# A change to a kernel

A Trainium2 kernel in Tile. Each change is traced through the code before it is run; then its result is given, and at the end why.

## The inputs

From the reference program:

~~~python
D_MODEL = 1024
BATCH = 1
SEQ = 256
DEPTH = 2
N_EVEN = (DEPTH + 1) // 2
N_ODD = DEPTH // 2
EPS = 1e-6
GDN_HEADS = D_MODEL // 256
GDN_DK = 128
GDN_DV = 128
GDN_CONV = 4
GDN_CHUNK = 64
SB_HEADS = D_MODEL // 128
SB_DH = 64
SB_BLOCK = 128
RET_HEADS = D_MODEL // 256
RET_DK = 256
RET_DV = 512
RET_CHUNK = 128
ROPE_BASE = 10000.0
FFN_HIDDEN = ((8 * D_MODEL // 3 + 255) // 256) * 256
GDN_QK = GDN_HEADS * GDN_DK
GDN_VW = GDN_HEADS * GDN_DV
SB_W = SB_HEADS * SB_DH
HYB_SPLITS = (GDN_QK, GDN_QK, GDN_VW, GDN_VW, GDN_HEADS, GDN_HEADS, SB_W, SB_W, SB_W)
HYB_IN = sum(HYB_SPLITS)
CONV_CH = 2 * GDN_QK + GDN_VW
MIX_W = GDN_VW + SB_W
RET_QK = RET_HEADS * RET_DK
RET_VW = RET_HEADS * RET_DV
RET_SPLITS = (RET_QK, RET_QK, RET_VW, RET_VW)
RET_IN = sum(RET_SPLITS)
MIX_WIDTH = D_MODEL
LRU_WIDTH = MIX_WIDTH // 2
LRU_BLOCKS = 8
LRU_BLOCK_DIM = LRU_WIDTH // LRU_BLOCKS
CONV_WIDTH = 4
LRU_C = 8.0
N_HEADS = 8
HEAD_DIM = (MIX_WIDTH - LRU_WIDTH) // N_HEADS
def setup_inputs(seed=0):
    out = dict(first_inputs(seed))
    for name, value in second_inputs(seed + 1).items():
        if name != "x":
            out[name + "_2"] = value
    return out
def setup_inputs(seed=0):
    import zlib
    import numpy as np
    out = dict(_drawn_inputs(seed))
    spreads = {}
    factors = {'sb_q_norm': 4.908,
     'sb_k_norm': 5.047,
     'lru_ba_2': 24.877,
     'lru_bx_2': 8.0,
     'cmp_pos_k_2': 33.556,
     'cmpk_b1_2': 50.342,
     'cmpk_b2_2': 64.0,
     'cmp_pos_v_2': 4.536,
     'cmpv_b1_2': 6.725,
     'cmpv_b2_2': 4.46,
     'gn_lru_g_2': 5.456,
     'gn_nsa_g_2': 5.116}
    for name, (base, spread) in spreads.items():
        noise = np.random.default_rng([zlib.crc32(name.encode()), seed]).standard_normal(out[name].shape)
        drawn = base * np.exp(spread * noise) if base else spread * noise
        out[name] = __import__('jax').numpy.asarray(drawn.astype(out[name].dtype))
    for name, factor in factors.items():
        out[name] = (out[name] * factor).astype(out[name].dtype)
    return out
~~~

## The kernel

This version passes the check below. Parts that the changes do not touch are left out, as marked.

~~~python
import numpy as np
import contextlib
import concourse.bass as bass
import concourse.tile as tile
from concourse import mybir
D, T, HID, NE = 1024, 256, 2816, 22
PAR = []
for _l in range(2):
    PAR += [(f"ada_b{_l}", 48), (f"nm{_l}", 8), (f"nf{_l}", 8)]
PAR += [("hconv", 48), ("sbq", 1), ("sbk", 1)]
for _l in range(2):
    PAR += [(f"bin{_l}", 16), (f"cw{_l}", 16), (f"cb{_l}", 4), (f"ba{_l}", 4), (f"bx{_l}", 4),
            (f"lam{_l}", 4), (f"gl{_l}", 4), (f"gn{_l}", 4), (f"posk{_l}", 32), (f"posv{_l}", 32),
            (f"l1g{_l}", 8), (f"l1b{_l}", 8), (f"l2g{_l}", 8), (f"l2b{_l}", 8),
            (f"kb2{_l}", 1), (f"kw2{_l}", 64), (f"vw2{_l}", 64)]
ROW = [("alog", 4), ("dtb", 4), ("gnorm", 128)]
for _l in range(2):
    ROW += [(f"bvs{_l}", 128), (f"bvw{_l}", 128), (f"bg{_l}", 24), (f"vb2{_l}", 128),
            (f"kb1{_l}", 64), (f"vb1{_l}", 64)]
def _offsets(table):
    out, o = {}, 0
    for n, w in table:
        out[n] = (o, w)
        o += w
    return out, o
PAR_AT, NPAR = _offsets(PAR)
ROW_AT, NROW = _offsets(ROW)
def columns(v):
    return np.asarray(v).reshape(-1, 128).T
def fm_units(w):
    n = w.shape[1] // 128
    return w.reshape(8, 128, n, 128).transpose(2, 1, 0, 3).reshape(n, 128, 1024)
def tm_units(w, cols):
    kc = 1024 // cols
    n = w.shape[1] // cols
    return w.reshape(8 // kc, kc, 128, n, cols).transpose(3, 0, 2, 1, 4).reshape(n * 8 // kc, 128, 1024)
def _nsa_order():
    idx = []
    for c in range(4):
        idx += list(range(64 * c, 64 * c + 64)) + list(range(256 + 64 * c, 256 + 64 * c + 64))
    return np.array(idx)
def constants():
# ... lines 43 to 45 left out
    C = {}
# ... lines 47 to 56 left out
    G = {}
# ... lines 58 to 70 left out
    R = {}
# ... lines 72 to 85 left out
    N = {}
# ... lines 87 to 102 left out
def _const_arrays():
    arrs, at = {}, {}
    for name, parts in constants().items():
        o, cols = {}, 0
        for n, a in parts.items():
            o[n] = (cols, a.shape[1])
            cols += a.shape[1]
        arrs[name] = np.concatenate([np.asarray(a, np.float32) for a in parts.values()], axis=1)
        at[name] = o
    return arrs, at
def pack(I):
    I = {k: np.asarray(v) for k, v in I.items()}
    A, _ = _const_arrays()
# ... lines 116 to 204 left out
AF = mybir.ActivationFunctionType
ALU = mybir.AluOpType
PSUM = bass.MemoryType.PSUM
DRAM = bass.MemoryType.DRAM
ALPHA = 4.0 ** 0.25
GATE_UNIT = 2.0 ** 15
RAWS, BIGS = 3, 2
ALL_STAGES = ("hyb", "ffn0", "ret", "ffn1", "mix0", "peer0", "mix1", "peer1")
def weave(main, *others):
    for _ in main:
        for o in others:
            next(o, None)
    for o in others:
        for _ in o:
            pass
def twice(steps):
    for _ in steps:
        next(steps, None)
        yield
class Body:
    def __init__(self, tc, I, out, stages=ALL_STAGES):
        self.tc, self.nc, self.I, self.out, self.stages = tc, tc.nc, I, out, stages
        self.at = _const_arrays()[1]
    def par(self, name):
        o, w = PAR_AT[name]
        return self.PAR[:, o:o + w]
    def row(self, name):
        o, w = ROW_AT[name]
        return self.ROW[:, o:o + w]
    def con(self, name, t=None, table="k_base"):
        o, w = self.at[table][name]
        return (self.BASE if t is None else t)[:, o:o + w]
    def load_const(self, pool, table, after=None):
        a = self.I[table]
        t = pool.tile([128, a.shape[1]], F32, name=table)
        self.load(t, a, after)
        return t
    def load(self, t, a, after=None):
        if after is None:
            self.nc.scalar.dma_start(t, a)
        else:
            with self.tc.issue_after(after.ins):
                self.nc.sync.dma_start(t, a)
    def ps(self, shape, tag="r", dt=F32):
        return (self.PA if tag == "a" else self.PR).tile(shape, dt, name="ps_" + tag, tag=tag)
    def load2(self, ap, pool=None):
        t = (pool or self.RAW).tile([128, 2, 1024], F32, name="raw", tag="raw")
        self.last_load = self.nc.sync.dma_start(t, ap.rearrange("u p f -> p u f"))
        return t
    def load_pair(self, ap, pool=None, t=None):
        if t is None:
            t = (pool or self.RAW).tile([128, 2, 1024], F32, name="raw", tag="raw")
        self.last_load = self.nc.sync.dma_start(t.rearrange("p u f -> p (u f)"), ap)
        return t
    def split(self, src, n=1024, pool=None, tag="w"):
        hi = self.HL.tile([128, 1024], F32R, name="whi", tag="whi")
        lo = self.HL.tile([128, 1024], F32R, name="wlo", tag="wlo")
        with self.behind("act"):
            self.last_hi = self.nc.scalar.activation(hi[:, :n], src, AF.Copy)
        with self.behind("dve"):
            self.last_split = self.nc.vector.tensor_sub(lo[:, :n], src, hi[:, :n].bitcast(F32))
        return hi, lo
    def behind(self, engine):
        n, ins = self.fence[engine]
        self.fence[engine] = (n - 1, ins)
        return self.tc.issue_after(ins) if 0 <= n < self.FENCED else contextlib.nullcontext()
    def units(self, ap, n):
        for i in range(0, n, 2):
            t = self.load2(ap[i:i + 2])
            for j in range(2):
                yield self.split(t[:, j, :])
    def fm_product(self, out, unit):
        nc = self.nc
        whi, wlo = unit
        for k in range(8):
            a, b = whi[:, k * 128:(k + 1) * 128], wlo[:, k * 128:(k + 1) * 128]
            nc.tensor.matmul(out, a, self.hhi[:, k, :], start=(k == 0), stop=False)
            nc.tensor.matmul(out, a, self.hlo[:, k, :], start=False, stop=False)
            nc.tensor.matmul(out, b, self.hhi[:, k, :], start=False, stop=(k == 7))
# ... lines 284 to 296 left out
    def narrow(self, W, w, n):
        nc = self.nc
        hi = W.tile([128, 8 * n], F32R, name="nhi", bufs=1)
        lo = W.tile([128, 8 * n], F32R, name="nlo", bufs=1)
# ... lines 301 to 308 left out
        t = W.tile([n, 256], F32, name="narrow")
# ... lines 310 to 314 left out
        yield out
    def out_product(self, outs, unit, ahi, alo, first, last, tis=(0, 1), halves=(0, 1)):
        nc = self.nc
        whi, wlo = unit
        for ti in tis:
            xh, xl = ahi[:, ti * 128:(ti + 1) * 128], alo[:, ti * 128:(ti + 1) * 128]
            for half in halves:
                s = slice(half * 512, half * 512 + 512)
                nc.tensor.matmul(outs[ti][half], xh, whi[:, s], start=first, stop=False)
                nc.tensor.matmul(outs[ti][half], xh, wlo[:, s], start=False, stop=False)
            for half in halves:
                s = slice(half * 512, half * 512 + 512)
                nc.tensor.matmul(outs[ti][half], xl, whi[:, s], start=False, stop=last)
    def out_tail(self, acc, tail):
        for ti in range(2):
            for half in range(2):
                for i, (unit, ahi, alo) in enumerate(tail):
                    self.out_product(acc, unit, ahi, alo, False, i == len(tail) - 1, tis=(ti,), halves=(half,))
    def acc4(self):
        return [[self.ps([128, 512], "a") for _ in range(2)] for _ in range(2)]
    def rsqrt(self, pool, src, n, scale, eps, name):
        nc = self.nc
        r = pool.tile([128, n], F32, name=name)
        nc.vector.tensor_scalar(r, src, scale, eps, op0=ALU.mult, op1=ALU.add)
        nc.gpsimd.tensor_tensor(r, r, self.con("mhalf")[:, 0:1].to_broadcast([128, n]), op=ALU.pow)
        return r
    def rsqrt2(self, pool, halves, eps, name):
        nc = self.nc
        r = pool.tile([128, 1], F32, name=name)
        nc.vector.tensor_scalar(r, halves[:, 0:1], halves[:, 1:2], eps, op0=ALU.add, op1=ALU.add)
        nc.gpsimd.tensor_tensor(r, r, self.con("mhalf"), op=ALU.pow)
        return r
    def to_fm(self, src, nk, hi, lo, scale=None, bias=None, first=0, diag=None, fence=True, full=None):
        nc = self.nc
        p4 = {}
        for k in range(0, nk, 2):
# ... lines 351 to 359 left out
            pv = p4[k].rearrange("p a b c -> p a (b c)")
            d = slice(first + k, first + k + 2)
            if scale is None:
                act = nc.scalar.activation(hi[:, d, :], pv, AF.Copy)
                dve = nc.vector.tensor_sub(lo[:, d, :], pv, hi[:, d, :].bitcast(F32))
            else:
                f = self.WK.tile([128, 2, 256], F32, name="fmf", tag="fmf") if full is None else full[:, d, :]
# ... lines 367 to 374 left out
    def new_m(self):
        m = self.HT.tile([128, 2, 8, 256], F32R, name="mm", tag="hh")
        self.mhi, self.mlo = m[:, 0], m[:, 1]
    def new_h(self):
        self.hh = self.HT.tile([128, 2, 8, 256], F32R, name="hh", tag="hh")
        self.hhi, self.hlo = self.hh[:, 0], self.hh[:, 1]
    def x_to_h(self, full=None):
        self.new_h()
        if self.pending is None:
            self.to_fm(lambda ti, k: self.X[:, ti, k * 128:(k + 1) * 128], 8, self.hhi, self.hlo)
        else:
            z, g, b, diag, _ = self.pending
            self.to_fm(lambda ti, k: z[:, ti, k * 128:(k + 1) * 128], 8, self.hhi, self.hlo, scale=g, bias=b, diag=diag,
                       full=full)
    def x_norm(self, acc=None, gt=None, norm=True):
        nc = self.nc
        P = self.WK
        self.rms = []
        for ti in range(2):
            ss = P.tile([128, 2], F32, name="nss", tag="nss")
            for half in range(2):
                s = slice(half * 512, half * 512 + 512)
                x = self.X[:, ti, s]
                t = P.tile([128, 512], F32, name="gres", tag="gres")
# ... lines 399 to 403 left out
            if norm:
                r = self.rsqrt2(P, ss, 1e-6, "nrs")
                d = P.tile([128, 128], F32, name="nrd", tag=f"nrd{ti}", bufs=1)
                nc.vector.tensor_scalar(d, self.ident, r[:, 0:1], None, op0=ALU.mult)
                self.rms.append(d)
    def mod_norm(self, gain, sc, sh):
        nc = self.nc
        g = self.WK.tile([128, 8], F32, name="gsc", tag="gsc")
        for k in range(0, 8, 2):
            nc.vector.scalar_tensor_tensor(g[:, k:k + 2], sc[:, k:k + 2], 1.0, gain[:, k:k + 2], op0=ALU.add, op1=ALU.mult)
        if not self.rms:
            self.x_norm()
        self.new_h()
        self.to_fm(lambda ti, k: self.X[:, ti, k * 128:(k + 1) * 128], 8, self.hhi, self.hlo, scale=g, bias=sh,
                   diag=self.rms)
        self.rms = []
    def ada_steps(self, l, groups, paired=False, pool=None):
        nc = self.nc
        mod = self.mod.setdefault(l, {})
        for i in groups:
            mod[i] = self.MOD.tile([128, 8], F32, name=f"mod{l}_{i}")
        order = [(i, c) for c in range(0, 8, 2) for i in groups] if paired else [(i, c) for i in groups for c in range(0, 8, 2)]
        for i, c in order:
            m, j = mod[i], i * 8 + c
            t2 = self.load2(self.I["ada"][l, j:j + 2]) if pool is None else None
            for q in range(2):
                if pool is None:
                    t = t2[:, q, :]
                else:
                    t = pool.tile([128, 1024], F32, name="adr", bufs=3)
# ... lines 434 to 438 left out
    def gate_row(self, l, i):
        nc = self.nc
        t = self.GT.tile([128, 1024], F32, name="gt", tag="gt")
        for half in range(2):
            p = self.ps([128, 4, 128])
            for k in range(4):
                c = half * 4 + k
                nc.tensor.matmul(p[:, k, :], self.mod[l][i][:, c:c + 1].to_broadcast([128, 128]), self.ident,
                                 start=True, stop=True)
            nc.scalar.activation(t[:, half * 512:half * 512 + 512], p.rearrange("p a b -> p (a b)"), AF.Copy)
        return t
    def out_all(self, acc, ap, hi, lo, n, first=0):
        U = {}
        order = [(first + i) % n for i in range(n)]
        for i, c in enumerate(order):
            if c not in U:
# ... lines 455 to 462 left out
    def hyb(self):
        nc, tc, I = self.nc, self.tc, self.I
        m = self.mod[0]
        self.mod_norm(self.par("nm0"), m[1], m[0])
        with tc.tile_pool(name="hy", bufs=1) as P, tc.tile_pool(name="hw", bufs=2) as W:
            K = P.tile([128, I["k_hyb"].shape[1]], F32, name="k_hyb")
            con = lambda n: self.con(n, K, "k_hyb")
            one = self.con("one")
            ab = P.tile([128, 64], F32, name="hab")
            kq = P.tile([128, 4, 2, 256], F32, name="kq")
            cvT = P.tile([128, 4, 256], F32, name="cvT")
            sqk = P.tile([128, 2, 4, 256], F32, name="sqk")
            sv = P.tile([128, 2, 512], F32, name="sv")
            sg = P.tile([128, 2, 512], F32, name="sg")
            qbd = P.tile([128, 4, 2, 256], F32, name="qbd")
            hc = P.tile([128, 48], F32, name="hch")
            nc.vector.tensor_scalar(hc, self.par("hconv"), 0.5, None, op0=ALU.mult)
            U = self.units(I["hyb_fm"], 20)
            def conv(p, ch, dst):
                xb = W.tile([128, 260], F32, name="xb")
                nc.vector.memset(xb[:, 0:4], 0.0)
                nc.scalar.activation(xb[:, 4:260], p, AF.Copy)
                w = hc[:, ch * 4:ch * 4 + 4]
                acc = W.tile([128, 256], F32, name="cacc")
                nc.scalar.activation(acc, xb[:, 1:257], AF.Copy, scale=w[:, 0:1])
                for j in range(1, 4):
                    nc.vector.scalar_tensor_tensor(acc, xb[:, 1 + j:257 + j], w[:, j:j + 1], acc,
                                                   op0=ALU.mult, op1=ALU.add)
                nc.scalar.activation(xb[:, 4:260], acc, AF.Tanh)
                nc.vector.scalar_tensor_tensor(dst, xb[:, 4:260], 1.0, acc, op0=ALU.add, op1=ALU.mult)
            def squares(ss, src, cols, n):
                s = W.tile([128, 256], F32, name="sqr")
                nc.scalar.activation(s, src, AF.Square)
                def sums():
                    for ti in range(2):
                        nc.tensor.matmul(ss[:, ti, cols:cols + n], s[:, ti * 128:(ti + 1) * 128],
                                         one if n == 1 else self.con("ind2"), start=True, stop=True)
                return sums
# ... lines 501 to 524 left out
            shi = P.tile([128, 4, 256], F32R, name="shi")
            slo = P.tile([128, 4, 256], F32R, name="slo")
            gn2 = P.tile([128, 128], F32, name="gn2")
            nc.vector.tensor_scalar(gn2, self.row("gnorm"), 0.5, None, op0=ALU.mult)
            def others():
# ... lines 530 to 539 left out
                V = self.units(I["hyb_tm"], 8)
# ... lines 541 to 551 left out
                gq8 = P.tile([128, 1], F32, name="gq8")
                nc.vector.tensor_scalar(gq8, self.par("sbq"), 0.125, None, op0=ALU.mult)
                nc.gpsimd.memset(qbd, 0.0)
                for i in range(8):
                    rx = W.tile([128, 2, 2, 64], F32, name="rsx")
# ... lines 557 to 590 left out
            O, vb0 = [], []
            weave(self.gdn(P, W, con, gates, norms, kq, cvT, ready, O, vb0), others(), self.ada_steps(0, (2, 4, 3)))
            gt = self.gate_row(0, 2)
            self.new_m()
# ... lines 595 to 598 left out
            lo = [mlo[:, c, :] for c in range(4)] + [slo[:, c, :] for c in range(4)]
            self.out_all(acc, I["hyb_out"], hi, lo, 8, first=4)
            self.x_norm(acc, gt)
    def gdn_gates(self, P, pab):
        nc = self.nc
        xx = P.tile([128, 2, 4], F32, name="gx")
        nc.vector.tensor_add(xx, pab[:, :, 0:4], self.row("dtb")[:, None, :].to_broadcast([128, 2, 4]))
        ax = P.tile([128, 2, 4], F32, name="gax")
        nc.scalar.activation(ax, xx, AF.Abs)
        nc.scalar.activation(ax, ax, AF.Exp, scale=-1.0)
        ea = P.tile([128, 4], F32, name="gea")
        nc.scalar.activation(ea, self.row("alog"), AF.Exp)
        beta = P.tile([128, 2, 4], F32, name="gbeta")
# ... lines 612 to 616 left out
        g = P.tile([128, 2, 4], F32, name="gg")
# ... lines 618 to 623 left out
        gc = P.tile([128, 2, 2, 4], F32, name="gc")
        nc.vector.tensor_copy(gc.rearrange("p a b c -> p a (b c)"), p)
        gcum, gtot = gc[:, 0], gc[:, 1]
        egc = P.tile([128, 2, 4], F32, name="egc")
        nc.scalar.activation(egc, gcum, AF.Exp)
        kd = P.tile([128, 4], F32, name="kdc")
# ... lines 630 to 632 left out
    def gdn_norms(self, P, ss):
        nc = self.nc
        r1 = self.rsqrt(P, ss.rearrange("p a b -> p (a b)"), 16, 1.0, 1e-6, "gr1").rearrange("p (a b) -> p a b", a=2)
        rk2 = P.tile([128, 2, 4], F32, name="gr2")
        nc.vector.tensor_mul(rk2, r1[:, :, 0:4], r1[:, :, 0:4])
        nc.vector.tensor_scalar(r1[:, :, 4:8], r1[:, :, 4:8], 128.0 ** -0.5, None, op0=ALU.mult)
        return r1, rk2
    def gdn(self, P, W, con, gates, norms, kq, cvT, ready, O, vb0):
# ... lines 641 to 644 left out
        br2 = P.tile([128, 2, 4], F32, name="gbr2")
        nc.vector.tensor_mul(br2, beta, rk2)
        bv = P.tile([128, 2, 4], F32, name="gbv")
        nc.vector.tensor_mul(bv, beta, r1[:, :, 0:4])
        bg = P.tile([128, 4], F32, name="gbg")
        nc.vector.tensor_mul(bg, egc[:, 1], br2[:, 1])
        D, LT, AT, X, XT, vb = [], [], [], [], [], []
        for n in range(2):
# ... lines 653 to 656 left out
            Dc = P.tile([128, 4, 128], F32, name=f"Dc{n}")
            Ds = P.tile([128, 4, 128], F32, name=f"Ds{n}")
# ... lines 659 to 679 left out
            x = P.tile([128, 4, 128], F32, name=f"X{n}")
            xt = P.tile([128, 4, 128], F32, name=f"XT{n}")
# ... lines 682 to 691 left out
        for n in range(2):
# ... lines 693 to 695 left out
            k = P.tile([128, 4, 128], F32, name=f"ktok{n}")
# ... lines 697 to 701 left out
        for lev in range(1, 7):
# ... lines 703 to 705 left out
            for n in range(2):
# ... lines 707 to 709 left out
                z = W.tile([128, 4, 64], F32, name=f"Z{n}")
# ... lines 711 to 722 left out
        for n in range(2):
            t = slice(n * 128, n * 128 + 128)
            v = P.tile([128, 4, 128], F32, name=f"vb{n}")
# ... lines 726 to 731 left out
        U = []
# ... lines 733 to 740 left out
        o = P.tile([128, 2, 4, 128], F32, name="go")
# ... lines 742 to 772 left out
    def gdn_out(self, P, o, r1, sq, sg, mhi, mlo):
        nc = self.nc
        so = P.tile([128, 2, 4], F32, name="goss")
# ... lines 776 to 790 left out
    def stick(self, P, W, con, sqk, qbd, sv, mhi, mlo):
        nc = self.nc
        for b in range(2):
            z = P.tile([128, 2, 768], F32, name="sbz")
            e = P.tile([128, 2, 768], F32, name="sbe")
# ... lines 796 to 842 left out
    def ffn(self, l, ada=()):
        nc, I = self.nc, self.I
        m = self.mod[l]
        self.mod_norm(self.par(f"nf{l}"), m[4], m[3])
        with self.tc.tile_pool(name="ff", bufs=2) as W:
            self.ffn_loop(l, self.ada_list(ada, W), W)
    def ada_list(self, ada, pool):
        for l, groups in ada:
            yield from self.ada_steps(l, groups, pool=pool)
    def ffn_loop(self, l, extra, W):
        nc, I = self.nc, self.I
# ... lines 854 to 857 left out
        for j in range(23):
            if j < 22:
# ... lines 860 to 865 left out
                a = W.tile([128, 256], F32, name="fa")
                nc.scalar.activation(a, p[:, 0, :], AF.Silu)
                nc.vector.tensor_mul(a, a, p[:, 1, :])
                ahi = W.tile([128, 256], F32R, name="fah", bufs=3)
                alo = W.tile([128, 256], F32R, name="fal", bufs=3)
# ... lines 871 to 887 left out
    def ret(self, ada=()):
        nc, tc, I = self.nc, self.tc, self.I
        m = self.mod[1]
        self.mod_norm(self.par("nm1"), m[1], m[0])
        with tc.tile_pool(name="re", bufs=1) as P, tc.tile_pool(name="rw", bufs=2) as W:
            K = self.load_const(P, "k_ret")
# ... lines 894 to 896 left out
            U = self.units(I["ret_fm"], 16)
            V = self.units(I["ret_tm"], 32)
            PT = P.tile([128, 4, 384], F32, name="rPT")
            extra = self.ada_list(ada, W)
            for h in range(4):
                qk = []
                for z in range(2):
# ... lines 904 to 906 left out
                    tc_ = W.tile([128, 2, 256], F32, name="rtc", bufs=1)
                    ts_ = W.tile([128, 2, 256], F32, name="rts", bufs=1)
                    nc.vector.tensor_mul(tc_, p, cosb)
                    nc.vector.tensor_mul(ts_, p, sinb)
                    r = W.tile([128, 2, 256], F32, name=f"rq{z}")
# ... lines 912 to 923 left out
            o = P.tile([128, 2, 4, 512], F32, name="ro")
            ss = P.tile([128, 2, 4], F32, name="rss")
            for h in range(4):
# ... lines 927 to 929 left out
                v = W.tile([128, 2, 512], F32, name="rv")
# ... lines 931 to 939 left out
                for ti in range(2):
                    next(extra, None)
                    d = W.tile([128, 512], F32, name="rdump", tag="rsil")
# ... lines 943 to 945 left out
            ohi = P.tile([128, 16, 256], F32R, name="rohi")
            olo = P.tile([128, 16, 256], F32R, name="rolo")
            for h in range(4):
# ... lines 949 to 951 left out
                for ti in range(2):
                    s = W.tile([128, 512], F32, name="rsil", tag="rsil")
                    nc.scalar.activation(s, outs[ti], AF.Silu)
                    nc.vector.scalar_tensor_tensor(o[:, ti, h, :], o[:, ti, h, :], r[:, ti * 4 + h:ti * 4 + h + 1], s,
                                                   op0=ALU.mult, op1=ALU.mult)
                self.to_fm(lambda ti, k, h=h: o[:, ti, h, k * 128:(k + 1) * 128], 4, ohi, olo, first=4 * h, fence=False)
            for _ in extra:
                pass
# ... lines 960 to 963 left out
    def mix(self, l):
        nc, tc, I = self.nc, self.tc, self.I
        self.x_to_h()
        par = lambda n: self.par(f"{n}{l}")
        with tc.tile_pool(name="mx", bufs=1) as P, tc.tile_pool(name="mw", bufs=2) as W:
            K = self.load_const(P, "k_nsa")
            con = lambda n: self.con(n, K, "k_nsa")
            U = self.units(I["sec_fm"][l], 16)
            bias = par("bin")
            w1 = P.tile([128, 2, 2048], F32, name="cw1", tag="cw1")
# ... lines 974 to 976 left out
            bd = P.tile([128, 4, 2, 128], F32, name="lbd")
            nc.sync.dma_start(bd.rearrange("p a b c -> p (a b c)"), I["sec_bd"][l])
            gw = P.tile([128, 192], F32, name="sgw")
            nc.sync.dma_start(gw, I["sec_g"][l])
            kbd = P.tile([128, 2, 2, 256], F32, name="kbd")
            nc.gpsimd.memset(kbd, 0.0)
            kv = P.tile([128, 2, 256], F32, name="skv", tag="skv")
# ... lines 984 to 994 left out
            q = P.tile([128, 4, 256], F32, name="snq")
            for i in range(4):
# ... lines 997 to 999 left out
                if i == 0:
                    pg = next(pg)
                    gts = P.tile([128, 2, 24], F32, name="sgts")
# ... lines 1003 to 1007 left out
            distr = P.tile([128, 2, 448], F32R, name="distr")
            slope = P.tile([128, 4, 128], F32R, name="slope")
# ... lines 1010 to 1018 left out
            vs = P.tile([128, 2, 256], F32, name="svs")
            o0 = ROW_AT[f"bvs{l}"][0]
            for ti in range(2):
                nc.vector.tensor_add(vs[:, ti, :], outs[ti], self.ROW[:, o0:o0 + 256])
            self.settle()
            yf = P.tile([128, 8, 256], F32, name="yf")
            weave(self.nsa(P, W, q, kbd, vs, kcb, vcb, gts, distr, slope, yf),
# ... lines 1026 to 1029 left out
            zz = P.tile([128, 2, 2048], F32, name="mz", tag="cw1")
            z = zz[:, 0, :].rearrange("p (a b) -> p a b", a=2)
            zs = P.tile([128, 2, 2], F32, name="mzs")
            for part in (0, 1):
                for i in range(4 * part, 4 * part + 4):
                    s = W.tile([128, 256], F32, name="ysq", tag="lr")
# ... lines 1036 to 1061 left out
    def layer_norm(self, z, zs, l, which, ti, half):
        nc, P = self.nc, self.WK
        if ti == half == 0:
            zn = self.BIG.tile([128, 2, 1024], F32, name="zn", tag="big")
# ... lines 1066 to 1073 left out
        d = P.tile([128, 128], F32, name="nrd", tag=f"nrd{ti}", bufs=1)
# ... lines 1075 to 1077 left out
    def ln_stats(self, z, zs, ti, half, dump):
        nc, P = self.nc, self.WK
        s = slice(half * 512, half * 512 + 512)
        if half == 0:
            self.lnm = P.tile([128, 4], F32, name="lnm", tag="lnm")
            self.lnv = P.tile([128, 2], F32, name="lnv", tag="lnv")
# ... lines 1084 to 1092 left out
        r = P.tile([128, 1], F32, name="lnr", tag="lnr")
# ... lines 1094 to 1097 left out
    def ln_rows(self, l, which):
        G = self.BIG.tile([128, 2, 1024], F32, name="lngb", tag="big")
        for i in range(2):
            self.load(G[:, i, :], self.I["lnrow"][l, 2 * which + i:2 * which + i + 1, :].to_broadcast([128, 1024]),
                      self.last_load)
        return G
    def finish(self, z, zs, l, which, ti, half):
# ... lines 1105 to 1112 left out
        G = self.last_rows
        y = self.BIG.tile([128, 2, 1024], F32, name="zn", tag="big")
# ... lines 1115 to 1122 left out
    def settle(self):
        if self.pending is None:
            return
        nc = self.nc
        z, rs = self.pending[0], self.pending[4]
        l, which = self.pend_rows
        G = self.ln_rows(l, which)
        with self.tc.issue_after(self.last_split.ins):
            for ti in range(2):
                nc.vector.scalar_tensor_tensor(self.X[:, ti, :], z[:, ti, :], rs[ti], G[:, 0, :], op0=ALU.mult, op1=ALU.mult)
                nc.vector.tensor_add(self.X[:, ti, :], self.X[:, ti, :], G[:, 1, :])
        self.pending = None
    def compress(self, l, P, W, kv, w1):
        nc = self.nc
        par = lambda n: self.par(f"{n}{l}")
        kcb = P.tile([128, 2, 32], F32, name="kcb")
        vcb = P.tile([64, 128], F32, name="vcb")
        nc.gpsimd.memset(kcb, 0.0)
        nc.gpsimd.memset(vcb, 0.0)
        for z, (pos, b1, w2) in enumerate((("posk", "kb1", "kw2"), ("posv", "vb1", "vw2"))):
            kp = W.tile([128, 32, 30], F32, name="kpos", bufs=1)
# ... lines 1144 to 1152 left out
            hid = W.tile([32, 64], F32, name="chid")
            nc.vector.tensor_add(hid[0:30, :], p[0:30, :], self.row(f"{b1}{l}")[0:30, :])
            x, y = hid[0:30, :], W.tile([32, 64], F32, name="chy")[0:30, :]
# ... lines 1156 to 1162 left out
            hT = W.tile([64, 32], F32, name="chT")
# ... lines 1164 to 1176 left out
    def lru_columns(self, l):
        nc = self.nc
        lam = self.par(f"lam{l}")
        s4 = self.S4[:, l]
        ab = s4[:, 1]
        nc.scalar.activation(ab, lam, AF.Abs)
        nc.scalar.activation(ab, ab, AF.Exp, scale=-1.0)
        nc.scalar.activation(ab, ab, AF.Ln, bias=self.con("one"))
        nc.vector.tensor_scalar(s4[:, 0], lam, -1.0, 0.0, op0=ALU.mult, op1=ALU.max)
        nc.vector.tensor_add(s4[:, 0], s4[:, 0], ab)
        nc.vector.tensor_scalar(s4[:, 0], s4[:, 0], 4.0, None, op0=ALU.mult)
        nc.vector.tensor_scalar(s4[:, 1], s4[:, 0], -1.0, None, op0=ALU.mult)
    def lru(self, l, P, W, U, bias, bd, yf):
# ... lines 1190 to 1192 left out
        bh = P.tile([128, 2, 4], F32, name="lbh")
        nc.vector.tensor_scalar(bh[:, 0], par("ba"), 0.5, None, op0=ALU.mult)
        nc.vector.tensor_scalar(bh[:, 1], par("bx"), 0.5, None, op0=ALU.mult)
        xb = P.tile([128, 4, 260], F32, name="lxb")
        nc.gpsimd.memset(xb[:, :, 0:4], 0.0)
        xc = P.tile([128, 4, 256], F32, name="lxc")
        u = P.tile([128, 4, 256], F32, name="lu")
        a = P.tile([128, 4, 256], F32, name="la")
        th = P.tile([128, 4, 256], F32, name="lth")
# ... lines 1202 to 1212 left out
        gg = P.tile([128, 4, 256], F32, name="lgg")
# ... lines 1214 to 1232 left out
    def lru_gates(self, W, bd, bh, s4, i, xc, u, a, th):
        nc = self.nc
        p = self.ps([128, 2, 256], "a")
        for z in range(2):
            nc.tensor.matmul(p[:, z, :], bd[:, i, z, :], xc[:, i, :], start=True, stop=True)
        r = W.tile([128, 256], F32, name="lr", tag="lr")
        nc.scalar.activation(r, p[:, 0, :], AF.Tanh, bias=bh[:, 0, i:i + 1], scale=0.5)
        nc.scalar.activation(u[:, i, :], p[:, 1, :], AF.Tanh, bias=bh[:, 1, i:i + 1], scale=0.5)
        nc.scalar.activation(a[:, i, :], r, AF.Exp, bias=s4[:, 1, i:i + 1], scale=s4[:, 1, i:i + 1])
        nc.scalar.activation(th[:, i, :], r, AF.Tanh, bias=s4[:, 0, i:i + 1], scale=s4[:, 0, i:i + 1])
    def nsa(self, P, W, q, kbd, vs, kcb, vcb, gts, distr, slope, yf):
        nc = self.nc
        AX = mybir.AxisListType.X
# ... lines 1246 to 1252 left out
        sc = P.tile([128, 16, 32], F32, name="nsc", tag="skv")
        pcv = pc.rearrange("p i (g n) -> p (i g) n", g=2)
        mc = P.tile([128, 2, 16], F32, name="nmc")
# ... lines 1256 to 1264 left out
        cT = P.tile([64, 8, 128], F32, name="ncT")
        def weights(c, ti):
            nk, d0 = 128 * (ti + 1), 128 * ti
            qs = q[:, c, ti * 128:(ti + 1) * 128]
            s = W.tile([128, 2, 2, 256], F32, name="ns")
            mx = W.tile([128, 2, 2], F32, name="nmx")
            sm = W.tile([128, 2, 2], F32, name="nsm")
# ... lines 1272 to 1285 left out
        def values(c, ti, po, s):
# ... lines 1287 to 1289 left out
            for g in range(2):
# ... lines 1291 to 1294 left out
                t = W.tile([128, 4, 128], F32, name=f"nsT{g}")
# ... lines 1296 to 1325 left out
    FEW = ((64, 64), (32, 32))
    DENSE = T - 96
    SPLIT = 48
    FIRST = 10
    UNIT = 2.2
    RANK = 1.35
    TOP = 1.3
    DEC = 5.0
    QUAD = 2.2
    def peer(self, l):
        nc, tc, I = self.nc, self.tc, self.I
        N, FEW = self.DENSE, self.FEW
        with tc.tile_pool(name="pz", bufs=1) as Z:
            self.few_pool = Z
            hk = Z.tile([128, 4, N], F16, name="hk")
            hf = Z.tile([128, 8, 256], F32, name="hf")
            groups = []
            for g, (n, first) in enumerate(FEW):
                few = Z.tile([128, n], U32, name=f"fidx{g}")
                fg = Z.tile([128, n], F32, name=f"fgate{g}")
                fs = Z.tile([128, n], F32, name=f"fs{g}")
                fx = Z.tile([128, 1024], F32, name=f"fx{g}", tag=f"fx{g}")
                pair = Z.tile([128, n], F32, name=f"fpair{g}")
                if n == 64:
                    nc.vector.tensor_add(pair, self.ident[:, 0:64], self.ident[:, 64:128])
                else:
                    nc.vector.tensor_reduce(pair, self.ident.rearrange("p (r n) -> p n r", n=n), axis=mybir.AxisListType.X,
                                            op=ALU.add)
                groups.append((n, first, few, fg, fs, fx, pair))
            sums = {}
            self.x_to_h(hf)
            with tc.tile_pool(name="pt", bufs=1) as P, tc.tile_pool(name="pm0", bufs=1) as M:
                prod = [M.tile([128, self.SPLIT, N], F32, name="prod0")]
                def u_products(w):
                    p = self.ps([128, N])
                    for k in range(8):
                        nc.tensor.matmul(p, w[:, k * 128:(k + 1) * 128], hf[:, k, 0:N], start=(k == 0), stop=(k == 7))
                    return p
                with tc.tile_pool(name="uf", bufs=self.FIRST // 2) as UF:
                    early = []
                    def ahead(i):
                        if i % 2 == 0 and 4 <= i < 4 + self.FIRST:
                            early.append(self.load_pair(I["pu"][l, (i - 4) // 2], UF))
                    with tc.tile_pool(name="hlw", bufs=2) as self.HL, tc.tile_pool(name="psw", bufs=2) as W:
                        best, rest = self.scores(l, P, W, ahead, prod[0].rearrange("p b t -> p (b t)")[:, -2048:])
                        for b in range(self.FIRST):
                            nc.scalar.activation(prod[0][:, b, :], u_products(early[b // 2][:, b % 2, :]), AF.Gelu_apprx_tanh)
                with tc.tile_pool(name="pm", bufs=1) as M:
                    prod.append(M.tile([128, 128 - self.SPLIT, N], F32, name="prod1"))
                    self.peer_units(l, P, M, groups, sums, hk, u_products, best, rest, prod)
            with tc.tile_pool(name="pe", bufs=1) as W:
                self.peer_end(l, W, groups, sums)
    def peer_units(self, l, P, M, groups, sums, hk, u_products, best, rest, prod):
        nc, tc, I = self.nc, self.tc, self.I
        N, SPLIT = self.DENSE, self.SPLIT
        at = lambda b: prod[b >= SPLIT][:, b - SPLIT * (b >= SPLIT), :]
        ru = self.HT.tile([128, 2, 2, 1024], F32, name="ru", tag="hh")
        big = [self.BIG.tile([128, 2, 1024], F32, name="frow", tag="big") for _ in range(2)]
        one = M.tile([128, 1, 1024], F32, name="frow1")
# ... lines 1385 to 1387 left out
        def u_load(b, alone):
            k = b // 2
            if k not in pairs:
                if alone and used[0] % 5 < 3:
                    pairs[k] = self.load_pair(I["pu"][l, k])
                else:
                    pairs[k] = self.load_pair(I["pu"][l, k], t=ru[:, used[1] % 2])
                    used[1] += 1
                used[0] += 1
            return pairs[k][:, b % 2, :]
        def u_unit(alone=True):
            b = state["made"]
            p = u_products(u_load(b, alone))
            t = state["built"]
            if t:
                g = M.tile([128, N], F32, name="gelu", bufs=2)
                nc.scalar.activation(g[:, 0:t], p[:, 0:t], AF.Gelu_apprx_tanh)
                self.gated = nc.vector.tensor_mul(at(b)[:, 0:t], at(b)[:, 0:t], g[:, 0:t])
            if t < N:
                nc.scalar.activation(at(b)[:, t:N], p[:, t:N], AF.Gelu_apprx_tanh)
            state["made"] += 1
        def few_tokens():
            order = [(z, g, j) for z in range(2) for g in range(len(groups)) for j in range(groups[g][0])]
            def fetch(i):
                z, g, j = order[i]
                r = ring[i % len(ring)]
                nc.gpsimd.indirect_dma_start(out=r, out_offset=None, in_=I["pv" if z else "pur"],
                                             in_offset=bass.IndirectOffsetOnAxis(groups[g][2][:, j:j + 1], 0),
                                             element_offset=l * 16384 * 1024)
                return r
            wait = [fetch(i) for i in range(len(ring))]
            for i, (z, g, j) in enumerate(order):
                n, first, few, fg, fs, fx, pair = groups[g]
                r = wait.pop(0)
                with tc.issue_after(self.mark):
                    if z == 0:
                        nc.vector.scalar_tensor_tensor(r, r, 1.0, fx, op0=ALU.mult, op1=ALU.mult, accum_out=fs[:, j:j + 1])
                    elif j == 0:
                        fa = sums[g] = self.few_pool.tile([128, 1024], F32, name=f"fa{g}", tag=f"fx{g}")
                        nc.vector.tensor_scalar(fa, r, fs[:, 0:1], None, op0=ALU.mult)
                    else:
                        fa = sums[g]
                        nc.vector.scalar_tensor_tensor(fa, r, fs[:, j:j + 1], fa, op0=ALU.mult, op1=ALU.add)
                if z == 0 and j % 16 == 15:
                    s = fs[:, j - 15:j + 1]
                    nc.scalar.activation(s, s, AF.Gelu_apprx_tanh)
                    nc.vector.tensor_mul(s, s, fg[:, j - 15:j + 1])
                if i + len(ring) < len(order):
                    wait.append(fetch(i + len(ring)))
                yield
        others = few_tokens()
        spare = [0.0]
        def pace(us):
            spare[0] += us
            while spare[0] > 0 and state["made"] < 128:
                spare[0] -= self.UNIT
                u_unit()
        def both(us):
            next(others)
            pace(us)
        iota4 = P.tile([128, 128, 4], F16, name="iota4")
        with tc.tile_pool(name="ptw", bufs=2) as W:
            self.ranks = W.tile([128, 16, 16, 8], BF16, name="ranks", bufs=1)
            with tc.issue_after(self.last_hi.ins):
                nc.scalar.activation(self.ranks.rearrange("p i a b -> p i (a b)"),
                                     self.con("iota")[:, 0:16, None].to_broadcast([128, 16, 128]), AF.Copy)
                nc.scalar.activation(iota4, self.con("iota")[:, :, None].to_broadcast([128, 128, 4]), AF.Copy)
            out = self.topk(W, W, best, 1, lambda us: pace(us / 4))
            half = W.tile([128, 128], U32, name="fhalf", bufs=1)
            row = W.tile([128, 128], F32, name="frows", bufs=1)
            nc.vector.tensor_copy(half, out[:, 1, :])
            nc.vector.tensor_scalar(half, half, 1, None, op0=ALU.logical_shift_right)
            nc.vector.scalar_tensor_tensor(row, half, 254.0, out[:, 1, :], op0=ALU.mult, op1=ALU.add)
            for n, first, few, fg, fs, fx, pair in groups:
                t = slice(first, first + n)
                for r in range(128 // n):
                    s, c = slice(r * n, r * n + n), slice(r * n, r * n + n)
                    nc.vector.scalar_tensor_tensor(few[s, :], out[t, 0, c], 2.0, row[t, c], op0=ALU.mult, op1=ALU.add)
                    nc.scalar.activation(fg[s, :], out[t, 2, c], AF.Copy)
            self.turn(W, out, hk, 1, N - 128)
            self.settle()
            for n, first, few, fg, fs, fx, pair in groups:
                for s in range(0, 128, n):
                    nc.scalar.activation(fx[s:s + n, :], self.X[first:first + n, 1, :], AF.Copy)
            pace(5.0)
            for r in rest:
                self.top16(W, *r, 128)
                pace(self.RANK)
            def several(us):
                if us == self.DEC:
                    for _ in range(4):
                        next(others)
                        us += 1.25
                pace(us)
            out = self.topk(W, W, best, 0, several)
            self.turn(W, out, hk, 0, 128)
        with tc.tile_pool(name="gw", bufs=2) as W:
            self.gbuild(W, iota4, hk, prod, state, both)
        left = 128 - state["made"]
        done, acc = 0, [self.ps([128, 2, N], "a") for _ in range(4)]
        todo = 2 * sum(n for n, *_ in groups)
        taken = [2 * 0]
        last = []
        def v_part(v, b, cs):
            for c in cs:
                nc.tensor.matmul(acc[c // 2][:, c % 2, :], v[:, c * 128:(c + 1) * 128], at(b),
                                 start=(b == 0 and c % 2 == 0), stop=(b == 127), skip_group_check=True)
        for b in range(128):
# ... lines 1496 to 1503 left out
            else:
                last.append((rv[:, b % 2, :], b))
            next(others, None)
            if b % self.MORE == 0:
                next(others, None)
        for _ in others:
            pass
        self.dense_acc = acc
# ... lines 1512 to 1514 left out
    MORE = 6
    def peer_end(self, l, W, groups, sums):
        nc, N, acc = self.nc, self.DENSE, self.dense_acc
        back = W.tile([128, 8, N], F32, name="pback")
# ... lines 1519 to 1528 left out
        for half in range(2):
            s = slice(half * 512, half * 512 + 512)
            for g, (n, first, few, fg, fs, fx, pair) in enumerate(groups):
                nc.tensor.matmul(outs[1][half][first:first + n, :], pair, sums[g][:, s], start=True, stop=True)
            for c in range(4):
                nc.tensor.transpose(outs[1][half][0:N - 128, c * 128:(c + 1) * 128], back[:, 4 * half + c, 128:N], self.ident)
        z = W.tile([128, 2, 1024], F32, name="pz_")
        zs = W.tile([128, 2, 2], F32, name="pzs")
# ... lines 1537 to 1542 left out
    def scores(self, l, P, W, ahead, lent):
        nc, I = self.nc, self.I
        sk = W.tile([128, 256], F32, name="subk", bufs=1)
        nc.sync.dma_start(sk, I["subk"][l])
        U = self.units(I["wq"][l], 16)
        best = [(P.tile([128, 8, 2, 16], F32, name=f"tm{ti}"), P.tile([128, 8, 2, 16], U32, name=f"tix{ti}"))
                for ti in range(2)]
        def keys(i, qt):
            p2 = self.ps([128, 2, 128], "a")
            for ti in range(2):
                nc.tensor.matmul(p2[:, ti, :], qt[:, ti * 128:(ti + 1) * 128], sk[:, (i % 2) * 128:(i % 2) * 128 + 128],
                                 start=True, stop=True)
            for ti in range(2):
                s = W.tile([128, 128], F32, name="psc", bufs=8) if ti else lent[:, i * 128:i * 128 + 128]
                nc.scalar.activation(s, p2[:, ti, :], AF.Copy)
                ranked[ti].append((s, *(a[:, i // 2, i % 2, :] for a in best[ti])))
        ranked = [[], []]
        late = None
        for i in range(16):
            p = self.ps([128, 256])
            self.fm_product(p, next(U))
            ahead(i)
            qt = W.tile([128, 256], F32, name="pq")
            nc.scalar.activation(qt, p, AF.Copy)
            if late is not None:
                keys(*late)
            late = (i, qt)
            while len(ranked[1]) > 2:
                self.top16(W, *ranked[1].pop(0), 128)
        keys(*late)
        for r in ranked[1]:
            self.top16(W, *r, 128)
        return best, ranked[0]
    def top16(self, W, src, m, ix, n):
        nc = self.nc
        t = W.tile([128, 128], F32, name="tk")
        nc.vector.max(m[:, 0:8], src)
        nc.vector.max_index(ix[:, 0:8], m[:, 0:8], src)
        nc.vector.match_replace(t[:, :n], m[:, 0:8], src, -3.0e38)
        nc.vector.max(m[:, 8:16], t[:, :n])
        self.mark = nc.vector.max_index(ix[:, 8:16], m[:, 8:16], t[:, :n]).ins
    def topk(self, P, W, best, ti, pace):
        nc = self.nc
        m, ix = best[ti]
        ixb = W.tile([128, 2, 16, 8], BF16, name="tixb", bufs=1)
        nc.vector.tensor_copy(ixb, ix.rearrange("p h c k -> p c k h"))
        cand = P.tile([128, 8, 80], F32, name="cand", bufs=1)
        for at, i, ni, nj in ((0, 0, 1, 16), (16, 1, 7, 8), (72, 8, 8, 1)):
# ... lines 1591 to 1593 left out
        cv = W.tile([128, 16, 8], F32, name="tcv", bufs=1)
        ci = W.tile([128, 16, 8], U32, name="tci", bufs=1)
        for h in range(8):
            self.top16(W, cand[:, h, :], cv[:, :, h], ci[:, :, h], 80)
            pace(self.TOP)
        out = W.tile([128, 3, 128], F32, name="tout", bufs=1)
        e = out[:, 2, :].rearrange("p (k h) -> p k h", h=8)
        nc.vector.tensor_tensor(e, cv, cv[:, 0:1, :].to_broadcast([128, 16, 8]), op=ALU.subtract)
        cif = ci.rearrange("p a b -> p (a b)")
        iu = W.tile([128, 128], U32, name="tiu", bufs=1)
        fi, fs = (W.tile([128, 128], F32, name=n, bufs=1) for n in ("tfi", "tfs"))
        fb = W.tile([128, 2, 16, 8], BF16, name="tfb", bufs=1)
# ... lines 1606 to 1608 left out
        nc.vector.tensor_copy(fb[:, 0].rearrange("p a b -> p (a b)"), fi)
        nc.vector.tensor_scalar(fs, fi, 8.0, 8.0, op0=ALU.mult, op1=ALU.add)
        nc.vector.scalar_tensor_tensor(fs, fi, 16.0, fs, op0=ALU.mult, op1=ALU.min)
        nc.vector.scalar_tensor_tensor(fs, fi, 64.0, fs, op0=ALU.add, op1=ALU.min)
        nc.vector.tensor_tensor(fb[:, 1].rearrange("p a b -> p (a b)"), cif, fs, op=ALU.subtract)
        for z in range(2):
            eq = W.tile([128, 16, 16, 8], BF16, name="teq", bufs=1)
# ... lines 1616 to 1619 left out
            nc.vector.tensor_tensor(out[:, z, :], eq[:, 0].rearrange("p a b -> p (a b)"),
                                    eq[:, 1].rearrange("p a b -> p (a b)"), op=ALU.add)
            pace(self.DEC)
        nc.scalar.activation(e, e, AF.Exp)
        sm = W.tile([128, 8], F32, name="tsm")
# ... lines 1625 to 1628 left out
    def turn(self, W, out, hk, ti, n):
        nc = self.nc
        p = self.ps([128, 3, 128], "a")
        for z in range(3):
            nc.tensor.transpose(p[:, z, :], out[:, z, :], self.ident)
        t = slice(ti * 128, ti * 128 + n)
        nc.scalar.activation(hk[:, 0:2, t], p[:, 0:2, 0:n], AF.Copy)
        nc.scalar.activation(hk[:, 2, t], p[:, 2, 0:n], AF.Copy, scale=GATE_UNIT)
        nc.vector.scalar_tensor_tensor(hk[:, 3, t], p[:, 2, 0:n], GATE_UNIT, hk[:, 2, t], op0=ALU.mult, op1=ALU.subtract)
    def gbuild(self, W, iota4, hk, prod, state, pace):
        nc, SPLIT = self.nc, self.SPLIT
        late = None
        for quad in range(self.DENSE // 4):
            t = slice(quad * 4, quad * 4 + 4)
            AB = W.tile([128, 2, 128, 4], F16, name="gAB")
            B2 = W.tile([128, 2, 128, 4], F16, name="gB2")
# ... lines 1645 to 1648 left out
            if late is not None:
                late()
            pace(self.QUAD)
            def late(AB=AB, B2=B2, t=t):
                p = self.ps([128, 4, 128], "a")
# ... lines 1654 to 1667 left out
    FENCE = 2
    FENCED = 1
    def run(self):
        nc, tc, I = self.nc, self.tc, self.I
        S = self.stages
        self.pending, self.rms = None, []
        self.fence = {"act": (-1, None), "dve": (-1, None)}
        with tc.tile_pool(name="cp", bufs=1) as CP, \
                tc.tile_pool(name="ht", bufs=1) as self.HT, \
                tc.tile_pool(name="pa_", bufs=4, space=PSUM) as self.PA, \
                tc.tile_pool(name="pr_", bufs=4, space=PSUM) as self.PR:
            self.X = CP.tile([128, 2, 1024], F32, name="X")
            self.PAR = CP.tile([128, NPAR], F32, name="par")
            self.BASE = CP.tile([128, I["k_base"].shape[1]], F32, name="k_base")
            self.ident = self.con("ident")
            self.ROW = CP.tile([128, NROW], F32, name="row")
            self.S4 = CP.tile([128, 2, 2, 4], F32, name="s4")
            first = [n for n in S if n in ("hyb", "ffn0", "ret", "ffn1")]
            if first:
                with tc.tile_pool(name="raw", bufs=3) as self.RAW, tc.tile_pool(name="hl", bufs=3) as self.HL, \
                        tc.tile_pool(name="mod", bufs=1) as self.MOD, tc.tile_pool(name="gtp", bufs=1) as self.GT, \
                        tc.tile_pool(name="wk", bufs=2) as self.WK:
                    self.crow = self.MOD.tile([128, 1024], F32, name="crow")
# ... lines 1691 to 1693 left out
                    self.mod = {}
                    first = self.ada_steps(0, (1, 0) if "hyb" in S else range(6), paired="hyb" in S)
                    next(first)
                    next(first)
                    at = self.last_load
                    self.load(self.X, I["x"].rearrange("(a p) d -> p a d", p=128), at)
                    self.load(self.BASE, I["k_base"], at)
                    if "hyb" in S:
                        self.x_norm()
                    for _ in first:
                        pass
                    if "hyb" in S:
# ... lines 1706 to 1729 left out
            with tc.tile_pool(name="raw2", bufs=RAWS) as self.RAW, tc.tile_pool(name="wk2", bufs=2) as self.WK, \
                    tc.tile_pool(name="big", bufs=BIGS) as self.BIG:
                for l in range(2):
                    if f"mix{l}" in S:
                        with tc.tile_pool(name="hl", bufs=3) as self.HL:
                            self.mix(l)
                    if f"peer{l}" in S:
                        self.peer(l)
                self.settle()
            if "peer1" not in S:
                for ti in range(2):
                    nc.sync.dma_start(self.out[0, ti * 128:ti * 128 + 128, :], self.X[:, ti, :])
    def start_loads(self):
        nc, I = self.nc, self.I
        nc.scalar.dma_start(self.BASE, I["k_base"])
        nc.scalar.dma_start(self.X, I["x"].rearrange("(a p) d -> p a d", p=128))
        nc.scalar.dma_start(self.PAR, I["par"])
        nc.scalar.dma_start(self.ROW, I["row"].to_broadcast([128, NROW]))
def kernel(**inputs):
    import concourse.bacc as bacc
    from concourse.bass_utils import run_bass_kernel_spmd
    arrays = {f"in_{k}_dram": v for k, v in pack(inputs).items()}
    nc = bacc.Bacc("TRN2", target_bir_lowering=False, num_devices=1)
    I = {k[3:-5]: nc.dram_tensor(k, v.shape, mybir.dt.from_np(v.dtype), kind="ExternalInput").ap()
         for k, v in arrays.items()}
    out = nc.dram_tensor("out_0_dram", (1, 256, 1024), F32, kind="ExternalOutput").ap()
    with tile.TileContext(nc) as tc:
        Body(tc, I, out).run()
    r = run_bass_kernel_spmd(nc, [arrays], core_ids=[0])
    return r.results[0]["out_0_dram"]
~~~

## The check

Each version is built for the chip and then run in the instruction-level simulator with its race detector on. The run must end, and the outputs must be finite and agree with the reference within bounds. A version can fail by a data race, a semaphore race, a deadlock, NaN or inf, wrong values, a read of memory that it has not written, or a refusal by the build. The simulator fills memory that was never written with NaN and refuses most reads of bytes that still belong to an earlier tile. Tile gives a tile its slot at its first write; tiles of one tag take their slots in the order in which the code first writes them, while other ready work may be reordered; a deadlock over slots is found when the kernel is built. The race detector takes semaphore waits and drains, with what follows from them, as order. Queue order serves between TensorE's matmuls and transposes, except in the row-tile case below; on another engine it does not order a compute instruction's write after an earlier compute instruction's read, whatever the distance. It also counts as data races, when nothing orders them, two engines on one PSUM bank and 32-partition quadrant, reads included; two matmuls from different row tiles of one tiling mode into one bank and quadrant; and two Pool instructions in which different Q7 cores both read or both write the same 16 partitions, the cores being counted from each operand's start partition. A wait on an engine's compute instruction covers its earlier compute instructions. Most reads of SBUF or PSUM bytes last written under another tensor's name are refused, padding included.

## Change 1, to the kernel above

~~~diff
--- before.py
+++ after.py
@@ -1368,6 +1368,10 @@
                             early.append(self.load_pair(I["pu"][l, (i - 4) // 2], UF))
                     with tc.tile_pool(name="hlw", bufs=2) as self.HL, tc.tile_pool(name="psw", bufs=2) as W:
                         best, rest = self.scores(l, P, W, ahead, prod[0].rearrange("p b t -> p (b t)")[:, -2048:])
+                        self.settle()
+                        for n, first, few, fg, fs, fx, pair in groups:
+                            for s in range(0, 128, n):
+                                nc.scalar.activation(fx[s:s + n, :], self.X[first:first + n, 1, :], AF.Copy)
                         for b in range(self.FIRST):
                             nc.scalar.activation(prod[0][:, b, :], u_products(early[b // 2][:, b % 2, :]), AF.Gelu_apprx_tanh)
                 with tc.tile_pool(name="pm", bufs=1) as M:
@@ -1416,6 +1420,7 @@
                                              element_offset=l * 16384 * 1024)
                 return r
             wait = [fetch(i) for i in range(len(ring))]
+            yield
             for i, (z, g, j) in enumerate(order):
                 n, first, few, fg, fs, fx, pair = groups[g]
                 r = wait.pop(0)
@@ -1464,12 +1469,8 @@
                     s, c = slice(r * n, r * n + n), slice(r * n, r * n + n)
                     nc.vector.scalar_tensor_tensor(few[s, :], out[t, 0, c], 2.0, row[t, c], op0=ALU.mult, op1=ALU.add)
                     nc.scalar.activation(fg[s, :], out[t, 2, c], AF.Copy)
+            next(others)
             self.turn(W, out, hk, 1, N - 128)
-            self.settle()
-            for n, first, few, fg, fs, fx, pair in groups:
-                for s in range(0, 128, n):
-                    nc.scalar.activation(fx[s:s + n, :], self.X[first:first + n, 1, :], AF.Copy)
-            pace(5.0)
             for r in rest:
                 self.top16(W, *r, 128)
                 pace(self.RANK)
~~~

### Trace

1. The diff, in order.
   - Hunk 1 (`peer`): adds `self.settle()` and the `fx` copies after `scores`. It touches `self.X`, one `big` tile `G`, tags `fx0` and `fx1`, and the sync, DVE and ACT queues.
   - Hunk 2 (`few_tokens`): adds a bare `yield` after the ring's first fetches.
   - Hunk 3 (`peer_units`): adds `next(others)` before `turn`. It removes the settle, the `fx` copies and `pace(5.0)`.

2. `settle` inputs. It needs `self.pending`, `self.pend_rows`, `self.last_load` and `self.last_split`. `x_to_h(hf)` reads `z` out of `self.pending` and does not clear it. `scores` runs 16 units, so `last_split` and `last_load` both name instructions already emitted. At i = 4, 6, 8, 10, 12 `ahead` makes five UF loads against `bufs=FIRST // 2` = 5. Both hints point backwards, so they form no cycle.

3. Could `G` lack a `big` slot? BIGS is 2. `z` holds one and `G` takes the other at its first DMA. The frow tiles are first written later, by `fetch` or unseen lines of `peer_units`. The order z, G, frow, frow stands: `z` and `G` are last read by settle's four DVE instructions, which are now emitted before `peer_units` begins. The new `next(others)` comes after them, so the frow fetches wait on completed work only.

4. Does the earlier write to `X` disturb a reader? With pending set, `x_to_h` takes its operands from `z`, and `scores` reads `hhi`, `hlo` and `sk`. No printed line between the new and old places reads `X`. The remaining `x_norm`, `finish` and `peer_end` lines are partly left out, but they are not called in that interval.

5. The `fx` copies. For (64, 64), s = 0 and 64 copy `X[64:128, 1, :]` to 128 partitions. For (32, 32), s = 0, 32, 64, 96 copy `X[32:64, 1, :]`. Each is one SBUF input to one SBUF output on ACT, at quadrant starts. Both groups are fully written before z = 0 reads `fx`; `fa`, which shares the tag, is first written at z = 1. The loop rebinds `n`, `first`, `few` and the rest, and `u_products` captures only `hf`, `N` and the kernel objects, so no closure changes.

6. Can ACT stall for ever? The ten Gelus are written behind `fx`, and `fx` waits for settle on DVE, which waits for `G` on sync. That load follows `last_load`, whose RAW slot frees through splits of earlier units. PE may fill the `r` slots, four of them, but nothing in settle needs the matmuls of `u_products`. The chain ends.

7. The generator. The first `next(others)` now fetches the ring and stops at the new yield. Those fetches read `few[:, j:j+1]` of group 0, and possibly later groups. The loop above has written every row: r = 0, 1 for n = 64 and r = 0..3 for n = 32. The ring itself is in left-out lines 1385 to 1387. The generator has 192 loop steps. `several` takes 4 at each of two DEC calls, hence 8, each of which now does the same step i as before, since the extra yield is spent already. Calls in `gbuild` are partly hidden, but their step numbers are unchanged; the trailing `for _ in others` drains it. No StopIteration arises that was absent.

8. The dropped `pace(5.0)`. Assuming hidden `state["made"]` starts at FIRST = 10, topk 1 adds 8·1.3/4 + 2·5/4 = 5.1. The rest adds 16·1.35 = 21.6, so 26.7/2.2 gives 13 units and made = 23; formerly 31.7 gave 15. The borrowed scores lie in prod0's last 2048 of 7680 columns, from 5632, inside b = 35. Fewer units before the rest is read widens that margin.

9. Later counts. Topk 0 adds 10.4 + 20, and 40 quads add 88 if paced once each: 145.1 gives 66 units, made = 76, left = 52 instead of 49. `left` is computed from `state["made"]`, and `u_unit` chooses by `state["built"]`. How lines 1496 to 1503 spend `left` is not shown; nothing printed fixes it to 49.

10. Ordering of the moved DMA. The Trainium skill's DMA page says only the full completion count shows that data landed. The fetch destinations and `few` are pool tiles, whose waits Tile generates.

11. Weighing. The riskiest new access is the early ring fetch into `big` slots that `z` and `G` held; it closes on `self.settle()` standing before `peer_units`. The residual doubt is the hidden use of `left`. The forecast is a pass.

Verdict before the run: it passes the check (chance of passing: 87 in 100).

### Result

The version passed the check. It also gave the right result on a Trainium2 chip.

## Why change 1 passed

A near version deadlocked:

~~~text
DeadlockException: Deadlock detected!
Tile frow_10144 (needed by I-10301, InstDMACopy from kernel.py::1414) is waiting for a slot of tag 'big' of pool 'big' (bufs=2); all of that tag's slots are held by frow_10143, zn_9208.
Tile raw_14895 (needed by I-14896, InstDMACopy from kernel.py::252) is waiting for a slot of tag 'raw' (without tag= or offset=, a tile's tag is its name) of pool 'raw2' (bufs=3); all of that tag's slots are held by raw_14667, raw_14729, raw_14825.
If the tiles on a line above must be live at the same time, raise bufs= for their tag or give some of them another tag.
  line 1758, in kernel: with tile.TileContext(nc) as tc:
~~~

From that version to this one:

~~~diff
--- before.py
+++ after.py
@@ -1369,4 +1369,8 @@
                     with tc.tile_pool(name="hlw", bufs=2) as self.HL, tc.tile_pool(name="psw", bufs=2) as W:
                         best, rest = self.scores(l, P, W, ahead, prod[0].rearrange("p b t -> p (b t)")[:, -2048:])
+                        self.settle()
+                        for n, first, few, fg, fs, fx, pair in groups:
+                            for s in range(0, 128, n):
+                                nc.scalar.activation(fx[s:s + n, :], self.X[first:first + n, 1, :], AF.Copy)
                         for b in range(self.FIRST):
                             nc.scalar.activation(prod[0][:, b, :], u_products(early[b // 2][:, b % 2, :]), AF.Gelu_apprx_tanh)
@@ -1468,9 +1472,4 @@
             next(others)
             self.turn(W, out, hk, 1, N - 128)
-            self.settle()
-            for n, first, few, fg, fs, fx, pair in groups:
-                for s in range(0, 128, n):
-                    nc.scalar.activation(fx[s:s + n, :], self.X[first:first + n, 1, :], AF.Copy)
-            pace(5.0)
             for r in rest:
                 self.top16(W, *r, 128)
~~~

The pool `big` has two slots (`BIGS` is 2). In the near version, at the ring fetch, the pending `z` still holds one, and `settle` needs the other for `G` before its DVE instructions can read `z` for the last time. What keeps this version right is that `self.settle()` now stands before `peer_units`, so the first writes under tag `big` come in the order z, `G`, frow, frow, and each frow waits only for work emitted earlier.

The near version has `next(others)` but leaves `self.settle()` after it. Its message shows the result: `frow_10144` waits for `big`, whose slots are held by `frow_10143` and `zn_9208`. The instruction is `nc.gpsimd.indirect_dma_start` in `fetch`. `zn_9208` is released only after settle, and `G` comes behind `frow_10144` in its tag's order, so settle never starts. The message does not name `G`; that link follows from the code and is likely. The second line, `raw_14895` on tag `raw`, is likely a consequence.

The kernel before the change ran settle ahead of the first `next(others)`, which was in `several`. The rule (slots taken at first write, in code order per tag) comes from the section on the check, not from a skill page; the message shows only which tiles hold the slots.

The trace in hindsight. The forecast was right. Step 3 decided it, with the order "z, G, frow, frow", and step 11 named that access as the riskiest. Recounted: 192 loop steps; 13 units against 15 after the rest is ranked; 66 units in all, so made is 76 and `left` 52 instead of 49. Steps 8 and 9 rested on the hidden start of `state["made"]`; the pass settles that the unseen use of `left` causes no failure here. Step 3 left open whether `fetch` writes the frow tiles; the near message shows that it writes `frow_10144`.

To carry over. When a generator's first fetches move earlier, list which tiles of the same pool tag are still held, and check that the code which frees them, with any tile of that tag it needs itself, is written before those fetches.
